# A change to a kernel

A Trainium2 kernel in raw Bass for eight cores. Each change is traced through the code before it is run; then its result is given, and at the end why.

## The inputs

From the reference program:

~~~python
D_MODEL = 1024
BATCH = 1
SEQ = 512
DEPTH = 1
MEM_LEN = 256
MLA_HEADS = 8
MLA_NOPE_DIM = 64
MLA_ROPE_DIM = 32
MLA_V_DIM = 64
MLA_Q_LORA = 384
MLA_KV_LORA = 256
FOX_HEADS = 8
FOX_HEAD_DIM = 64
MEM_HEADS = 4
MEM_HEAD_DIM = 128
N_BRANCHES = 3
D_FF = 2816
BLOCK_Q = 128
ROPE_THETA = 10000.0
LN_EPS = 1e-5
RMS_EPS = 1e-6
DEEPNORM_ALPHA = (2.0 * DEPTH) ** 0.25
DEEPNORM_BETA = (8.0 * DEPTH) ** -0.25
MLA_W = MLA_HEADS * MLA_V_DIM
FOX_W = FOX_HEADS * FOX_HEAD_DIM
MEM_W = MEM_HEADS * MEM_HEAD_DIM
IN_COLS = MLA_Q_LORA + MLA_KV_LORA + MLA_ROPE_DIM + 3 * FOX_W + FOX_HEADS + MEM_W + N_BRANCHES * D_MODEL
kernel_name = "hybrid_mla_fox_memxattn_macaron_deepnorm"
_drawn_inputs = setup_inputs
def setup_inputs(seed: int = 0) -> dict:
    key = jax.random.key(seed)
    ks = jax.random.split(key, 32)
    L = DEPTH
    def nrm(k, shape, scale):
        return jax.random.normal(k, shape, jnp.float32) * scale
    x = nrm(ks[0], (BATCH, SEQ, D_MODEL), 1.0)
    mem = nrm(ks[1], (BATCH, MEM_LEN, D_MODEL), 1.0)
    start = jax.random.randint(ks[2], (BATCH, 1), 0, 1024, dtype=jnp.int32)
    positions = (start + jnp.arange(SEQ, dtype=jnp.int32)[None, :]).astype(jnp.int32)
    return {
        "x": x,
        "mem": mem,
        "positions": positions,
        "ln1_g": 1.0 + nrm(ks[3], (L, D_MODEL), 0.02),
        "ln1_b": nrm(ks[4], (L, D_MODEL), 0.02),
        "ffn1_w_in": nrm(ks[5], (L, D_MODEL, 2 * D_FF), D_MODEL ** -0.5),
        "ffn1_w_down": nrm(ks[6], (L, D_FF, D_MODEL), D_FF ** -0.5 * DEEPNORM_BETA),
        "w_in": nrm(ks[7], (L, D_MODEL, IN_COLS), D_MODEL ** -0.5),
        "b_gate": nrm(ks[8], (L, N_BRANCHES * D_MODEL), 0.01),
        "mla_q_norm": 1.0 + nrm(ks[9], (L, MLA_Q_LORA), 0.02),
        "mla_w_uq": nrm(ks[10], (L, MLA_Q_LORA, MLA_HEADS * (MLA_NOPE_DIM + MLA_ROPE_DIM)), MLA_Q_LORA ** -0.5),
        "mla_kv_norm": 1.0 + nrm(ks[11], (L, MLA_KV_LORA), 0.02),
        "mla_w_ukv": nrm(ks[12], (L, MLA_KV_LORA, MLA_HEADS * (MLA_NOPE_DIM + MLA_V_DIM)), MLA_KV_LORA ** -0.5),
        "fox_b_f": 2.0 + nrm(ks[13], (L, FOX_HEADS), 0.5),
        "mem_w_kv": nrm(ks[14], (L, D_MODEL, 2 * MEM_W), D_MODEL ** -0.5),
        "w_br_mla": nrm(ks[15], (L, MLA_W, D_MODEL), MLA_W ** -0.5),
        "w_br_fox": nrm(ks[16], (L, FOX_W, D_MODEL), FOX_W ** -0.5),
        "w_br_mem": nrm(ks[17], (L, MEM_W, D_MODEL), MEM_W ** -0.5),
        "w_out": nrm(ks[18], (L, D_MODEL, D_MODEL), D_MODEL ** -0.5 * DEEPNORM_BETA),
        "ln2_g": 1.0 + nrm(ks[19], (L, D_MODEL), 0.02),
        "ln2_b": nrm(ks[20], (L, D_MODEL), 0.02),
        "ffn2_w_in": nrm(ks[21], (L, D_MODEL, 2 * D_FF), D_MODEL ** -0.5),
        "ffn2_w_down": nrm(ks[22], (L, D_FF, D_MODEL), D_FF ** -0.5 * DEEPNORM_BETA),
        "ln3_g": 1.0 + nrm(ks[23], (L, D_MODEL), 0.02),
        "ln3_b": nrm(ks[24], (L, D_MODEL), 0.02),
    }
def setup_inputs(seed=0):
    import zlib
    import numpy as np
    out = dict(_drawn_inputs(seed))
    spreads = {}
    factors = {'ln1_g': 2.942,
     'b_gate': 34.779,
     'mla_q_norm': 8.0,
     'mla_kv_norm': 8.0,
     'fox_b_f': 3.046,
     'ln2_g': 2.806,
     'ln2_b': 2.919,
     'ln3_g': 8.443,
     'ln3_b': 8.278}
    for name, (base, spread) in spreads.items():
        noise = np.random.default_rng([zlib.crc32(name.encode()), seed]).standard_normal(out[name].shape)
        drawn = base * np.exp(spread * noise) if base else spread * noise
        out[name] = __import__('jax').numpy.asarray(drawn.astype(out[name].dtype))
    for name, factor in factors.items():
        out[name] = (out[name] * factor).astype(out[name].dtype)
    return out
~~~

## The kernel

This version passes the check below. Parts that the changes do not touch are left out, as marked.

~~~python
from contextlib import ExitStack
import numpy as np
import concourse.bass as bass
from concourse import mybir
F32 = mybir.dt.float32
F32R = mybir.dt.float32r
I32 = mybir.dt.int32
ALU = mybir.AluOpType
ACT = mybir.ActivationFunctionType
AX = mybir.AxisListType
CORES = 8
P = 128
S, D, M = 512, 1024, 256
OWN = S // CORES
KD = D // P
NT = S // P
FF = 2816
NF = FF // P
HEADS, MEM_HEADS = 8, 4
NOPE, ROPE, DV = 64, 32, 64
# ... lines 21 to 24 left out
ALPHA = 2.0 ** 0.25
LN_EPS, RMS_EPS = 1e-5, 1e-6
NEG = -1e30
NB = 512
# ... lines 29 to 57 left out
BLOCK_ORDER = ([("up1", 2 * NF), ("dn1", NF), ("mk", 4), ("mv", 4)]
# ... lines 59 to 69 left out
FROM, USED, USES = [], {}, {}
def use(name, blocks):
    USED[name], USES[name] = len(FROM), len(blocks)
# ... lines 73 to 99 left out
PAIR_OF = {USED[f"p{_p}{_f}"]: (_f - PLAIN, _p) for _f in range(PLAIN, NF) for _p in "abcd"}
# ... lines 101 to 106 left out
LOADS += range(USED["dn1"], len(FROM))
SPLIT = [n for name in USED for n in uses_of(name)
         if name in ("dn1", "uK0", "kf") or name[:3] in ("ckv", "fv_") or name[:2] in ("up", "pa", "pb", "pc", "pd", "mk", "mv", "fk")]
GROUPS = []
for _s in STEPS:
    if _s[0] in "LTVt":
        continue
    if _s[:3] == "fv_":
        GROUPS += [f"fv{t}" for t in range(NT)] if _s == "fv_0" else []
# ... lines 116 to 120 left out
BANK = {g: i % 4 for i, g in enumerate(GROUPS)}
BY_VECTOR = {g for g in GROUPS if g in ("cqF", "fv3") or g[:2] in ("uV", "br") or g[0] in "gb"}
def ordinals(names):
    return {g: i + 1 for i, g in enumerate(names)}
# ... lines 125 to 128 left out
def shape_constants():
# ... lines 130 to 132 left out
    c[:, P + OWN:2 * P + OWN] = 1.0
    c[:, 2 * P + OWN:3 * P + OWN] = 0.5 * np.tile(np.eye(OWN), (2, 2))
    s = c[:, 3 * P + OWN:]
    half = ROPE // 2
    inv = (10000.0 ** (-np.arange(half, dtype=np.float64) / half)).astype(np.float32)
    s[NOPE:NOPE + half, 0] = inv
    s[NOPE + half:NOPE + ROPE, 0] = inv
    s[NOPE:NOPE + half, 1] = -1.0
    s[NOPE + half:NOPE + ROPE, 1] = 1.0
# ... lines 142 to 147 stand in the diff
    query = OWN * core + np.arange(P) % OWN
    mask = np.where(token[None, :] <= query[:, None], 0.0, NEG).astype(np.float32)
    seen = (token < OWN * (core + 1)).astype(np.float32)
    return mask, seen
def layer_program(nc, xT, x, memT, positions, weights, consts, mask_in, seen_in, ones_in, gate_bias, q_norm, kv_norm,
                  forget_bias, ln1_g, ln1_b, ln2_g, ln2_b, ln3_g, ln3_b, out):
    with ExitStack() as ctx:
        base = (nc.sbuf_base + 31) // 32 * 32
        limit = nc.sbuf_usable_end
# ... lines 157 to 171 left out
        xhi = at("xhi", [P, KD, S], F32R, 80)
        xlo = at("xlo", [P, KD, S], F32R, 96)
        hhi = at("hhi", [P, RING, S], F32R, 112)
        hlo = at("hlo", [P, RING, S], F32R, 120)
        silu = at("silu", [P, 2, S], F32, 128)
        X = at("X", [P, NT, D], F32, 80)
        own = X[:, 0, 0:NB]
        res = at("res", [P, 2, D], F32, 96)
        memstage = at("memstage", [P, KD, M], F32, 48)
        lng = at("lng", [P, D], F32, 32)
        lnb = at("lnb", [P, D], F32, 36)
        merged = at("merged", [P, NB], F32, 82)
        Kmla = at("Kmla", [P, HEADS, S], F32, 84)
        Vmla = at("Vmla", [P, NT, S], F32, 100)
        gates = at("gates", [P, 3, NB], F32, 108)
        mk = at("mk", [P, MEM_HEADS, M], F32, 140)
        mv = at("mv", [P, 2, 512], F32, 144)
        Vfox = at("Vfox", [P, NT, S], F32, 122)
        branch = at("branch", [P, NB], F32, 130)
# ... lines 191 to 202 left out
        ident, stacked = cst[:, 0:P], cst[:, P:P + OWN]
        ones, halves_mean = cst[:, P + OWN:2 * P + OWN], cst[:, 2 * P + OWN:3 * P + OWN]
        small = cst[:, 3 * P + OWN:]
        params = at("norm_gains_and_forget_bias", [P, 8], F32, 138 + CONSTS / 256)
        moments = at("moments", [P, 24], F32, 138 + (CONSTS + 8) / 256)
        stats = moments[:, 0:12].rearrange("p (a b) -> p a b", b=6)
        mvar, rstd = moments[:, 12:14], moments[:, 14:16]
# ... lines 210 to 233 left out
        q_sb = at("q_sb", [P, NB], F32, 177)
# ... lines 235 to 239 left out
        ln2 = [at(f"ln2_{i}", [P, NB], F32, 155 + 2 * i) for i in range(2)]
        ln3 = [at(f"ln3_{i}", [P, NB], F32, (130, 146)[i]) for i in range(2)]
        res2 = at("res2", [P, NB], F32, 140)
        x2 = at("x2", [P, NB], F32, 142)
        alpha_ident = at("alpha_ident", [P, P], F32, 152)
        halves_off = at("halves_off_mean", [P, P], F32, 152.5)
        ident_r = at("ident_r", [P, P], F32R, 148)
        res3_hi, res3_lo = at("res3_hi", [P, NB], F32R, 140), at("res3_lo", [P, NB], F32R, 144)
        x3 = at("x3", [P, NB], F32, 144)
# ... lines 249 to 251 left out
        ua = at("ua", [P, 2, NB], F32, 38)
        hid = at("hid", [P, 2, NB], F32, 42)
# ... lines 254 to 264 left out
        HI = [at(f"whi_{i}", [P, 1024], F32R, o) for i, o in enumerate((0, 4, 8, 12, 116))]
# ... lines 266 to 273 left out
        LATE = USED["dn1"] + 6
        def raw_places(n):
            if n in PAIR_OF:
                i, part = PAIR_OF[n]
                if part in "cd":
                    return [f"r{1 + i % 2}" if part == "c" else f"d{i % 2}"]
                return [f"x{4 + (part == 'b')}" if i == 0 else f"s{2 * ((i - 1) % 3) + (part == 'b')}"]
# ... lines 281 to 325 left out
        for n in SPLIT:
            if n >= FIRST:
                slots = [4] if FROM[n] in MEMORY else range(4 if n < USED["cq"] else 2)
                hi_place[n], hi_before[n] = oldest(slots, hi_place, lambda c: 0)
        ps = ctx.enter_context(nc.psum_tensor("ps", [P, 8, NB], F32))
        def sem(name):
            return ctx.enter_context(nc.semaphore(name))
        w_raw = {c: sem(f"w_raw_{c}") for c in raw_at}
        combo_sum, combo_hi, combo_lo = (sem(f"combo_{n}") for n in ("sum", "hi", "lo"))
        w_sums, p1_out, u2_out, u3_out = sem("w_sums"), sem("p1_out"), sem("u2_out"), sem("u3_out")
# ... lines 336 to 342 stand in the diff
        gb_in = [sem(f"gb_in{i}") for i in range(3)]
        x_hi, x_lo, zeroed = sem("x_hi"), sem("x_lo"), sem("zeroed")
        first_in = [sem(f"first_in{i}") for i in range(len(CHUNKS))]
        first_hi, first_lo = sem("first_hi"), sem("first_lo")
        silu_done, h_done, hs_hi, hs_lo = sem("silu_done"), sem("h_done"), sem("hs_hi"), sem("hs_lo")
        mT_hi, mT_lo = sem("mT_hi"), sem("mT_lo")
        y_done, ln_v, ln_sd = sem("y_done"), sem("ln_v"), sem("ln_sd")
        t_done, t_hi, t_lo = sem("t_done"), sem("t_hi"), sem("t_lo")
        mem_ev = sem("mem_ev")
        grp_done, ev_act, ev_vec = sem("grp_done"), sem("ev_act"), sem("ev_vec")
        rms_v, cq_n = sem("rms_v"), sem("cq_n")
        ck_v, ck_n, ck_hi, ck_lo = sem("ck_v"), sem("ck_n"), sem("ck_hi"), sem("ck_lo")
        tab_v, tab_s, fg_s, fg_v, rot = (sem(n) for n in ("tab_v", "tab_s", "fg_s", "fg_v", "rot"))
        k_rope = sem("k_rope")
        s_done, masked, mx_done, ex_done = sem("s_done"), sem("masked"), sem("mx_done"), sem("ex_done")
        rc_done, pn_done, pt_done, pt_ev = sem("rc_done"), sem("pn_done"), sem("pt_done"), sem("pt_ev")
        pv_done, o_ev = sem("pv_done"), sem("o_ev")
        gate_t, mg_v, own_moved, alpha_v = sem("gate_t"), sem("mg_v"), sem("own_moved"), sem("alpha_v")
        mt_done, mt_act, mt_vec = sem("mt_done"), sem("mt_act"), sem("mt_vec")
        n2_v, n2_mean, n2_sd, res3_v = sem("n2_v"), sem("n2_mean"), sem("n2_sd"), sem("res3_v")
        x2_done, x2_act, x2_vec = sem("x2_done"), sem("x2_act"), sem("x2_vec")
        ht_done, ht_ev = sem("ht_done"), sem("ht_ev")
        n3_v, n3_mean, n3_sd = sem("n3_v"), sem("n3_mean"), sem("n3_sd")
        low_by_pool = {n: USED["dn1"] < n < USED["cq"] for n in SPLIT}
# ... lines 367 to 372 left out
        def wait_group(eng, g):
            if g in NO_BLOCK:
                eng.wait_ge(grp_done, NO_BLOCK[g])
            else:
                name = {"uV3": "uK0", "fv3": "fv_3"}.get(g, g + "_1" if g[0] == "g" else g)
                eng.wait_ge(w_used, last_of(name) + 1)
# ... lines 379 to 402 left out
        HALF = (slice(0, S // 2), slice(S // 2, S))
        Z_AB, Z2, Z5 = (0, 2), 3, 1
        def zone(bank):
            return ps[:, bank, HALF[0]]
        blk = ctx.enter_context(nc.Block())
        @blk.sync
        def _(sp):
            def load(n):
                if n == LATE:
                    sp.wait_ge(w_used, USED["dn1"])
                if n == K_FREE:
                    sp.wait_ge(hs_lo, 8)
                    sp.dma_start(lng[:], ln1_g.partition_broadcast(P)).then_inc(ln1_in, 16)
                    sp.dma_start(lnb[:], ln1_b.partition_broadcast(P)).then_inc(ln1_in, 16)
                elif n == V_FREE:
                    sp.wait_ge(w_used, last_of("dn1") + 1)
                elif n == A_FIRST:
                    sp.wait_ge(t_done, NT)
                elif n == E_FREE:
                    sp.wait_ge(pv_done, 2)
                    wait_emptied(sp, "uV3")
                    sp.wait_ge(rot, 8)
                    sp.wait_ge(f_rows, 16 * 4)
                    sp.wait_ge(k_rope, 16)
                elif n == A_FREE:
                    sp.wait_ge(pv_done, 6)
                elif n in range(X_FREE, X_FREE + 8, 2):
                    sp.wait_ge(w_used, USED["fv_0"] + (n - X_FREE) // 2 + 1)
                elif n == X_FREE + 8:
                    sp.wait_ge(w_used, last_of("fv_3") + 1)
                elif n == P_FREE:
                    sp.wait_ge(pv_done, len(PAIRS))
                if raw_before[n] >= 0:
                    sp.wait_ge(w_used, raw_before[n] + 1)
                sp.dma_start(raw_of(n), weights[FROM[n], :, 0:WIDTH.get(n, 1024)]).then_inc(w_raw[raw_place[n]], 16)
            xk = xT.rearrange("(k p) n -> p k n", p=P)
            for i, (k, k_end) in enumerate(CHUNKS):
                sp.dma_start(xstage[:, k:k_end, :], xk[:, k:k_end, :]).then_inc(x_in[i], 16)
                if i >= 2:
                    first_blocks(sp, i)
# ... lines 443 to 445 left out
            sp.dma_start(cst[:], consts).then_inc(c_in, 16)
            sp.dma_start(mask[:], mask_in).then_inc(k_in, 16)
            with nc.allow_non_contiguous_dma(reason="small per-feature parameters"):
                sp.dma_start(params[:, 0:KQ], q_norm.rearrange("(c p) -> p c", p=P)).then_inc(k_in, 16)
                sp.dma_start(params[:, KQ:KQ + KKV], kv_norm.rearrange("(c p) -> p c", p=P)).then_inc(k_in, 16)
                sp.dma_start(params[0:HEADS, 5:6], forget_bias.rearrange("(p a) -> p a", a=1)).then_inc(k_in, 16)
            sp.dma_start(seen[0:HEADS, :], seen_in.partition_broadcast(HEADS)).then_inc(tab_in, 16)
            late = LOADS.index(USED["dn1"] + 14)
            for n in LOADS[early:late]:
                load(n)
                if n == USED[f"pb{PLAIN + 1}"]:
                    sp.dma_start(memstage[:], memT.rearrange("(k p) n -> p k n", p=P)).then_inc(mem_in, 16)
# ... lines 458 to 465 stand in the diff
            sp.dma_start(out[:, 0:NB], x3[LOW, :]).then_inc(y_out, 16)
            sp.wait_ge(y_out, 16 * 2)
        @blk.gpsimd
        def _(pool):
            nc.gpsimd.memset(zeros[:], 0.0).then_inc(zeroed, 1)
            for n in SPLIT[FIRST:]:
                if low_by_pool[n]:
                    pool.wait_ge(w_hi, highs[n])
                    nc.gpsimd.tensor_tensor(parts_of(n)[1][:], RAW[raw_place[n]][:], parts_of(n)[0][:].bitcast(F32),
                                            ALU.subtract).then_inc(w_lo_pool, 1)
# ... lines 476 to 482 stand in the diff
                by_halves(gates[:, i, :], gate_bias[br * D:(br + 1) * D], gb_in[i])
            pool.wait_ge(w_used, K_LAST)
            pool.dma_start(Kfox[NOPE + 1:NOPE + 2, :, :], ones_in[None]).then_inc(f_rows, 16)
            pool.dma_start(Qfox[NOPE:NOPE + 1, :, :], ones_in[None, :, 0:OWN]).then_inc(f_rows, 16)
            pool.wait_ge(rot, 4)
            pool.wait_ge(w_used, USED["uK0"])
            pool.dma_start(Kmla[NOPE:QK_MLA, :, :],
                           kf[NOPE:QK_MLA, :].unsqueeze(1).broadcast_to([ROPE, HEADS, S])).then_inc(k_rope, 16)
            pool.wait_ge(fg_v, 4)
# ... lines 492 to 496 left out
            pool.wait_ge(w_used, USED["a0"])
# ... lines 498 to 500 left out
        def _(act):
            upto = [FIRST]
            def high(n):
                i, part = PAIR_OF.get(n, (0, "a"))
                if part == "a":
                    wait_raw(act, n)
                else:
                    act.wait_ge(w_sums, 4 * i + SUMS_BEFORE[part])
                if hi_before[n] >= 0:
                    act.wait_ge(w_used, hi_before[n] + 1)
# ... lines 511 to 523 left out
            def load_table(func):
                nc.scalar.activation(unused, small[:, 2:3], func)
            R = slice(NOPE, QK_MLA)
            def hidden_part(f):
                act.wait_ge(h_done, f + 1)
                if f >= RING:
                    act.wait_ge(w_used, USED["dn1"] + f - RING + 1)
# ... lines 531 to 535 left out
            for i, (k, k_end) in enumerate(CHUNKS):
                cols = slice(k * P, k_end * P)
                act.wait_ge(x_in[i], 16)
                copy(xhi[:, k:k_end, :], xstage[:, k:k_end, :]).then_inc(x_hi, 1)
# ... lines 540 to 542 left out
            def mem_empty(dst, src, name):
                act.wait_ge(w_used, USED[name] + 1)
# ... lines 545 to 547 left out
            def silu_of(f):
                if f < PLAIN:
                    act.wait_ge(w_used, USED[f"up{f}"] + 1)
                    if f >= 2:
                        act.wait_ge(h_done, f - 1)
                    nc.scalar.activation(silu[:, f % 2, :], ps[:, 2 * (f % 2), :], ACT.Silu).then_inc(silu_done, 1)
                else:
                    act.wait_ge(c12, f - PLAIN + 1)
                    nc.scalar.activation(silu[:, f % 2, :], silu[:, f % 2, :], ACT.Silu).then_inc(silu_done, 1)
# ... lines 557 to 567 left out
            for f in range(PLAIN, NF):
# ... lines 569 to 572 left out
                copy(P1s[:], zone(Z_AB[f % 2])).then_inc(p1_out, 1)
# ... lines 574 to 579 left out
                copy(U2s[f % 2][:], zone(Z_AB[f % 2])).then_inc(u2_out, 1)
# ... lines 581 to 592 left out
                act.wait_ge(w_used, USED[f"pd{f}"] + 1)
                if i:
                    act.wait_ge(c22, i)
                copy(U3s[:], zone(Z_AB[f % 2])).then_inc(u3_out, 1)
                highs_after(USED[f"pd{f}"], USED["cq"])
            silu_of(NF - 1)
            act.wait_ge(c_in, 16)
            act.wait_ge(tab_v, 8)
            nc.scalar.activation(sines[R, :], angle[R, :], ACT.Sin, scale=small[R, 1:2]).then_inc(tab_s, 1)
            nc.scalar.activation(turned_abs[R, :], angle[R, :], ACT.Abs).then_inc(tab_s, 1)
            act.wait_ge(tab_s, 2)
            nc.scalar.activation(cosines[R, :], turned_abs[R, :], ACT.Sin, scale=-1.0,
                                 bias=small[R, 4:5]).then_inc(tab_s, 1)
            load_table(ACT.Sqrt)
            for f in range(RING, NF):
                hidden_part(f)
                highs_after(USED["dn1"] + f - RING, USED["cq"])
# ... lines 610 to 616 stand in the diff
                    copy(xq[:], turned(0)[:, :, LOW])
                copy(x1hi[:, :, t * P:(t + 1) * P], turned(t)).then_inc(t_hi, 1)
            deviation(P, ln_v, 3, ln_sd)
            deviation(P, ln_v, 9, ln_sd)
            turn_high(0)
            turn_high(1)
            deviation(P, ln_v, 15, ln_sd)
            def empty(g, dst, src, scale=None):
                wait_group(act, g)
                copy(dst, src, scale).then_inc(ev_act, 1)
# ... lines 627 to 629 left out
            for st in STEPS:
# ... lines 631 to 635 left out
                elif st in ("mq", "fq"):
                    if st == "mq":
                        deviation(P, ln_v, 21, ln_sd)
# ... lines 639 to 645 left out
                elif st == "kf":
                    wait_group(act, st)
                    act.wait_ge(k_in, 16 * 4)
                    nc.scalar.activation(kf[0:HEADS, :], ps[0:HEADS, bank, :], ACT.Identity,
                                         bias=params[0:HEADS, 5:6]).then_inc(fg_s, 1)
                    copy(kf[R, :], ps[R, bank, :]).then_inc(ev_act, 1)
                elif st == "ssq":
                    wait_group(act, st)
                    nc.scalar.activation(rq[:], ps[:, bank, 0:OWN], ACT.Sqrt, scale=1.0 / QL,
                                         bias=small[:, 3:4]).then_inc(ev_act, 1)
                elif st == "ssk":
                    wait_group(act, st)
                    nc.scalar.activation(rk[:], ps[:, bank, :], ACT.Sqrt, scale=1.0 / KVL,
                                         bias=small[:, 3:4]).then_inc(ev_act, 1)
# ... lines 660 to 665 left out
                    nc.scalar.activation(fsum[0:HEADS, :], fsum[0:HEADS, :], ACT.Ln, bias=1.0).then_inc(fg_s, 1)
# ... lines 667 to 685 left out
                elif st[:3] == "fv_":
                    if st == "fv_3":
                        for t in range(NT - 1):
                            empty(f"fv{t}", Vfox[:, t, :], ps[:, BANK[f"fv{t}"], :])
                elif st == "uV1":
                    act.wait_ge(t_done, NT)
                    copy(own[HIGH, :], X[LOW, 0, NB:D]).then_inc(own_moved, 1)
                elif st[0] == "L":
# ... lines 694 to 700 left out
                    nc.scalar.activation(prob[:, a % 2, 0:pair_keys(kind)], src, ACT.Exp, bias=nmax[:, a % 2:a % 2 + 1],
# ... lines 702 to 723 left out
            def deviation_of_halves(v, done):
                act.wait_ge(v, 4)
                nc.scalar.activation(rstd[:, 0:1], var, ACT.Sqrt, bias=small[:, 2:3]).then_inc(done, 1)
# ... lines 727 to 742 left out
            load_table(ACT.Sqrt)
            deviation_of_halves(n3_v, n3_sd)
            act.wait_ge(n3_v, 8)
            act.dma_start(out[:, NB:D], x3[HIGH, :]).then_inc(y_out, 16)
        @blk.vector
        def _(dve):
            upto = [sum(n < USED["cq"] for n in SPLIT)]
            def low(n):
                if not low_by_pool[n]:
# ... lines 752 to 754 left out
                    nc.vector.tensor_tensor(parts_of(n)[1][:], RAW[raw_place[n]][:], parts_of(n)[0][:].bitcast(F32),
                                            ALU.subtract).then_inc(w_lo_vec, 1)
# ... lines 757 to 760 left out
            def rest(dst, src, hi):
                return nc.vector.tensor_tensor(dst, src, hi.bitcast(F32), ALU.subtract)
            R = slice(NOPE, QK_MLA)
# ... lines 764 to 766 left out
            def rotary_angles(stage):
# ... lines 768 to 774 left out
                if stage == 0:
                    dve.wait_ge(tab_in, 32)
                    dve.wait_ge(c_in, 16)
                    nc.vector.tensor_scalar(angle[R, :], pos[R, :], small[R, 0:1], None, ALU.mult).then_inc(tab_v, 1)
                    dve.wait_ge(tab_v, 1)
                    nc.vector.tensor_scalar(turns[R, :], angle[R, :], 0.5 / np.pi, magic, ALU.mult, ALU.add
                                            ).then_inc(tab_v, 1)
                    dve.wait_ge(tab_v, 2)
                    nc.vector.tensor_scalar(turns[R, :], turns[R, :], magic, None, ALU.subtract).then_inc(tab_v, 1)
                    return
                for n in (2 * stage - 2, 2 * stage - 1):
                    dve.wait_ge(tab_v, 3 + n)
                    nc.vector.scalar_tensor_tensor(angle[R, :], turns[R, :], -parts[n], angle[R, :], ALU.mult,
                                                   ALU.add).then_inc(tab_v, 1)
# ... lines 789 to 792 left out
            def combo_sums():
                b11, b12 = xstage[:, 0:4, HALF[0]], xstage[:, 0:4, HALF[1]]
                b21, b22 = xstage[:, 4:8, HALF[0]], xstage[:, 4:8, HALF[1]]
                nc.vector.tensor_tensor(COMBO["T1"][:], b12, b11, ALU.subtract).then_inc(combo_sum, 1)
                nc.vector.tensor_tensor(COMBO["T3"][:], b22, b12, ALU.subtract).then_inc(combo_sum, 1)
                low(FIRST)
                dve.wait_ge(combo_sum, 1)
                nc.vector.tensor_tensor(COMBO["T2"][:], b22, COMBO["T1"][:], ALU.subtract).then_inc(combo_sum, 1)
                dve.wait_ge(combo_sum, 3)
                nc.vector.tensor_tensor(COMBO["T4"][:], b21, COMBO["T2"][:], ALU.subtract).then_inc(combo_sum, 1)
# ... lines 803 to 808 left out
            def pair_sums(f, part):
# ... lines 810 to 813 left out
                if part == 0:
                    wait_raw(dve, USED[f"pa{f}"])
                    wait_raw(dve, USED[f"pb{f}"])
                    if i >= 2:
                        dve.wait_ge(w_used, USED[f"pd{f - 2}"] + 1)
                    nc.vector.tensor_tensor(d[:], a[:, 0:512], b[:, 0:512], ALU.subtract).then_inc(w_sums, 1)
                    nc.vector.tensor_tensor(c[:, 512:1024], b[:, 0:512], b[:, 512:1024], ALU.add).then_inc(w_sums, 1)
                elif part == 1:
                    dve.wait_ge(w_sums, 4 * i + 2)
                    nc.vector.tensor_tensor(c[:, 0:512], c[:, 512:1024], a[:, 0:512], ALU.subtract).then_inc(w_sums, 1)
                else:
                    dve.wait_ge(w_sums, 4 * i + 3)
                    nc.vector.tensor_tensor(b[:, 0:512], a[:, 512:1024], c[:, 0:512], ALU.subtract).then_inc(w_sums, 1)
            def join_11(f):
                dve.wait_ge(p1_out, f - PLAIN + 1)
                dve.wait_ge(w_used, USED[f"pa{f}"] + 1)
                nc.vector.tensor_tensor(silu[:, f % 2, HALF[0]], P1s[:], zone(Z2), ALU.add).then_inc(c11, 1)
            def join_22(f):
                dve.wait_ge(u3_out, f - PLAIN + 1)
                nc.vector.tensor_tensor(h[:, f, HALF[1]], U3s[:], zone(Z5), ALU.add).then_inc(c22, 1)
            def join_12(f):
                dve.wait_ge(p3_done, f - PLAIN + 1)
                dve.wait_ge(u2_out, f - PLAIN + 1)
                nc.vector.tensor_tensor(silu[:, f % 2, HALF[1]], U2s[f % 2][:], zone(Z5), ALU.add).then_inc(c12, 1)
            def hidden(f):
# ... lines 839 to 851 stand in the diff
                dve.wait_ge(x_hi, i + 1)
                rest(xlo[:, k:k_end, :], xstage[:, k:k_end, :], xhi[:, k:k_end, :]).then_inc(x_lo, 1)
                dve.wait_ge(first_hi, i + 1)
                rest(LO_FIRST[:, :, cols], RAW_FIRST[:, :, cols], HI_FIRST[:, :, cols]).then_inc(first_lo, 1)
            combo_sums()
            hidden(0)
            hidden(1)
            for part in range(3):
                pair_sums(PLAIN, part)
            low(USED[f"pa{PLAIN}"])
            for i in range(len(COMBO)):
                combo_low(i)
            for f in range(PLAIN, NF):
# ... lines 865 to 882 left out
                if f > PLAIN:
                    hidden(f - 1)
                low(USED[f"pb{f}"])
                if f == MEM_AFTER - 1:
                    dve.wait_ge(w_used, USED[f"pb{PLAIN}"] + 1)
                    dve.wait_ge(mT_hi, 1)
                    rest(mTlo[:], memstage[:], mThi[:]).then_inc(mT_lo, 1)
                elif 9 <= f < 12:
                    rotary_angles(f - 9)
                elif f > MEM_AFTER + 8 and f - MEM_AFTER - 9 < RING:
                    hidden_rest(f - MEM_AFTER - 9)
            low(USED["dn1"])
# ... lines 895 to 900 stand in the diff
                r = res[:, t % 2, :]
                y = ps[:, 2 * t:2 * t + 2, :].rearrange("p a n -> p (a n)")
                if t < NT - 1:
# ... lines 904 to 922 stand in the diff
                dve.wait_ge(t_hi, t + 1)
                rest(x1lo[:, :, t * P:(t + 1) * P], turned(t), x1hi[:, :, t * P:(t + 1) * P]).then_inc(t_lo, 1)
            norm(0); norm(1); turn_low(0); turn_low(1)
            norm(2); norm(3); turn_low(2); turn_low(3)
            dve.wait_ge(k_in, 16 * 4)
            swap = [(k + ROPE // 2) % ROPE for k in range(ROPE)]
            def rotate(v, t, sin, cos, first):
                if first:
                    dve.wait_ge(rot, first)
                nc.vector.stream_shuffle(t, v, swap).then_inc(rot, 1)
                dve.wait_ge(rot, first + 1)
                nc.vector.tensor_tensor(t, t, sin, ALU.mult).then_inc(rot, 1)
                nc.vector.tensor_tensor(v, v, cos, ALU.mult).then_inc(rot, 1)
                dve.wait_ge(rot, first + 3)
                nc.vector.tensor_tensor(v, v, t, ALU.add).then_inc(rot, 1)
            H8 = slice(0, HEADS)
            for st in STEPS:
                bank = BANK.get(st)
                if st[:3] == "ckv":
                    j = int(st[3])
                    wait_emptied(dve, st)
                    nc.vector.tensor_tensor(csq[:, j, :], craw[:, j, :], craw[:, j, :], ALU.mult).then_inc(ck_v, 1)
                    if j == KKV - 1:
                        dve.wait_ge(ck_v, KKV)
                        nc.vector.tensor_tensor(csq[:, 0, :], csq[:, 0, :], csq[:, 1, :], ALU.add).then_inc(ck_v, 1)
                elif st == "cqF":
# ... lines 949 to 952 left out
                    nc.vector.tensor_tensor(cTsq[:], cT[:], cT[:], ALU.mult).then_inc(rms_v, 1)
                elif st == "ssq":
# ... lines 955 to 957 left out
                    for k in range(KQ):
                        nc.vector.scalar_tensor_tensor(cT[:, k, :], cT[:, k, :], params[:, k:k + 1], rq[:], ALU.mult,
                                                       ALU.mult).then_inc(cq_n, 1)
                elif st == "ssk":
# ... lines 962 to 964 left out
                    for k in range(KKV):
                        nc.vector.scalar_tensor_tensor(craw[:, k, :], craw[:, k, :], params[:, KQ + k:KQ + k + 1], rk[:],
                                                       ALU.mult, ALU.mult).then_inc(ck_n, 1)
# ... lines 968 to 970 left out
                elif st == "V1":
# ... lines 972 to 979 left out
                    nc.vector.scalar_tensor_tensor(fneg[H8, :], kf[H8, :], 0.0, fsum[H8, :], ALU.min,
                                                   ALU.subtract).then_inc(fg_v, 1)
                    dve.wait_ge(fg_v, 1)
                    nc.vector.tensor_tensor_scan(fsum[H8, :], seen[H8, :], fneg[H8, :], 0.0, ALU.mult,
                                                 ALU.add).then_inc(fg_v, 1)
                    dve.wait_ge(fg_v, 2)
                    nc.vector.tensor_scalar(fneg[H8, 0:OWN], fsum[H8, 0:OWN], -1.0, None, ALU.mult).then_inc(fg_v, 1)
                    nc.vector.tensor_scalar(fneg[H8, OWN:S], fsum[H8, OWN:S], fsum[H8, S - 1:S], -1.0,
                                            ALU.subtract, ALU.mult).then_inc(fg_v, 1)
# ... lines 989 to 992 left out
                elif st == "fk3":
                    dve.wait_ge(s_done, 6)
                    nc.vector.tensor_scalar(alpha_ident[:], ident, ALPHA, None, ALU.mult).then_inc(alpha_v, 1)
                    nc.vector.tensor_tensor(halves_off[:], ident, halves_mean, ALU.subtract).then_inc(alpha_v, 1)
                elif st == "fv_3":
                    wait_group(dve, "fv3")
                    nc.vector.tensor_copy(Vfox[:, NT - 1, :], ps[:, BANK["fv3"], :]).then_inc(ev_vec, 1)
                elif st[0] == "g" and st[-1] == "1":
# ... lines 1001 to 1003 left out
                    nc.vector.tensor_tensor(gates[:, i, :], gates[:, i, :], ps[:, BANK[st[:2]], :],
                                            ALU.add).then_inc(ev_vec, 1)
                elif st[:2] == "br":
# ... lines 1007 to 1014 left out
                    for part, cols in enumerate([slice(0, NB)] if i < 2 else COLUMN_HALVES):
                        nc.vector.scalar_tensor_tensor(dst[:, cols], gates[:, i, cols], 1.0, ps[:, bank, cols], ALU.add,
                                                       ALU.mult).then_inc(mg_v if i == 2 and part == 0 else ev_vec, 1)
                    if i == 1:
                        wait_emptied(dve, st)
                        nc.vector.tensor_tensor(merged[:], merged[:], branch[:], ALU.add).then_inc(mg_v, 1)
                elif st[0] == "L":
# ... lines 1022 to 1027 left out
                    if kind != "mem":
                        if a >= 2:
                            dve.wait_ge(pt_done, a - 1)
                        nc.vector.tensor_tensor(prob[:, a % 2, :], src, mask[:], ALU.add).then_inc(masked, 1)
                        dve.wait_ge(masked, a - 1)
                        src = prob[:, a % 2, :]
                    nc.vector.tensor_reduce(nmax[:, c], src, AX.X, ALU.max, negate=True).then_inc(mx_done, 1)
# ... lines 1035 to 1037 left out
                    nc.vector.tensor_scalar(prob[:, a % 2, 0:n], prob[:, a % 2, 0:n], rinv[:, c], None,
                                            ALU.mult).then_inc(pn_done, 1)
# ... lines 1040 to 1042 left out
            nc.vector.tensor_scalar(mT[:, 4:8, :], ps[:, 6, 0:4 * OWN].rearrange("p (k q) -> p k q", q=OWN), 0.5, None,
                                    ALU.mult).then_inc(mt_vec, 1)
            def own_norm(g, gain, bias, dst, v, mean, sd, p_in):
                y = ps[:, BANK[g], :]
                wait_group(dve, g)
                nc.vector.bn_stats(stats[:, 0, :], y).then_inc(v, 1)
                dve.wait_ge(v, 1)
                nc.vector.bn_aggr(mvar, moments[:, 0:6]).then_inc(v, 1)
# ... lines 1051 to 1053 left out
                nc.vector.scalar_tensor_tensor(var, delta, delta, both[:, 1:2], ALU.mult, ALU.add).then_inc(v, 1)
                dve.wait_ge(p_in, 16 * 4)
                nc.vector.scalar_tensor_tensor(res2[:], y, both[:, 0:1], gain[:], ALU.subtract, ALU.mult).then_inc(v, 1)
                dve.wait_ge(sd, 1)
                nc.vector.reciprocal(rstd[:, 0:1], rstd[:, 0:1]).then_inc(v, 1)
                dve.wait_ge(v, 6)
                for cols in COLUMN_HALVES:
                    nc.vector.scalar_tensor_tensor(dst[:, cols], res2[:, cols], rstd[:, 0:1], bias[:, cols], ALU.mult,
                                                   ALU.add).then_inc(v, 1)
# ... lines 1063 to 1066 left out
            nc.vector.tensor_copy(ident_r[:], ident).then_inc(res3_v, 1)
            nc.vector.tensor_scalar(res3_hi[:], x2[:], ALPHA, None, ALU.mult).then_inc(res3_v, 1)
            dve.wait_ge(res3_v, 2)
            nc.vector.scalar_tensor_tensor(res3_lo[:], x2[:], ALPHA, res3_hi[:].bitcast(F32), ALU.mult,
                                           ALU.subtract).then_inc(res3_v, 1)
            for j, w in enumerate(UP2_CHUNKS):
# ... lines 1073 to 1076 left out
                nc.vector.scalar_tensor_tensor(hid[:, j % 2, 0:w], ua[:, j % 2, 0:w], 0.5, ps[:, BANK[f"b{j}"], 0:w],
                                               ALU.mult, ALU.mult).then_inc(ev_vec, 1)
            own_norm("dn2", *ln3, x3, n3_v, n3_mean, n3_sd, ln3_in)
        @blk.tensor
        def _(pe):
            mm = nc.tensor.matmul
# ... lines 1083 to 1091 left out
            def feature_block(n, bank, xs, width=S):
# ... lines 1093 to 1095 left out
                ins.then_inc(w_used, 1)
            def own_columns(ns, lhs, width, bank, k0=0, chunks=None, fresh=True):
                for i, n in enumerate(ns):
                    wait_raw(pe, n)
                    k = k0 + i
                    for half, rows in enumerate((LOW, HIGH)):
                        ins = mm(ps[rows, bank, 0:width], lhs[:, k, :], raw_of(n)[:, half * width:(half + 1) * width],
                                 start=fresh and k == 0, stop=k == (chunks or len(ns)) - 1)
                    ins.then_inc(w_used, 1)
            def own_chunks(ns, lhs, width, bank):
                for i, n in enumerate(ns):
                    wait_raw(pe, n)
                    for half, rows in enumerate((LOW, HIGH)):
                        ins = mm(ps[rows, bank, 0:width], lhs[:, 2 * i + half, :],
                                 raw_of(n)[:, half * width:(half + 1) * width],
                                 start=i == 0, stop=i == len(ns) - 1)
                    ins.then_inc(w_used, 1)
            pe.wait_ge(zeroed, 1)
            for _ in range(6):
                mm(ps[:, 7, 0:M], zeros[:, 0:P], zeros[:], start=True, stop=True)
            for i, (k, k_end) in enumerate(CHUNKS):
                pe.wait_ge(x_lo, i + 1)
                pe.wait_ge(first_lo, i + 1)
                for n in range(FIRST):
                    for kk in range(k, k_end):
                        ins = feature_part(n, kk, n, (xhi, xlo))
                    if k_end == KD:
                        ins.then_inc(w_used, 1)
# ... lines 1124 to 1128 left out
            def memory_values(j):
                n = USED[f"mv{j}"]
                wait_low(pe, n)
                for k in range(2):
                    for kb in range(2):
                        for i, (mp, w) in enumerate(passes((mThi, mTlo), parts_of(n))):
                            ins = mm(ps[:, 6 + kb, :], mp[:, 2 * j + k, kb * P:(kb + 1) * P], weights_of(w, NB)[:, k, :],
                                     start=j == 0 and k == 0 and i == 0, stop=j == 3 and k == 1 and i == 2)
                ins.then_inc(w_used, 1)
            xs = [xhi, xlo]
            FACTOR = {"B11": [x_[:, 0:4, HALF[0]] for x_ in xs], "B21": [x_[:, 4:8, HALF[0]] for x_ in xs],
                      "B22": [x_[:, 4:8, HALF[1]] for x_ in xs]}
            FACTOR |= {k: [COMBO_HI[k], COMBO_LO[k]] for k in COMBO}
            def product(n, half, factor, bank, fresh=False):
                for k in range(KD // 2):
                    for i, (w, xp) in enumerate(passes(parts_of(n), FACTOR[factor])):
                        w_k = w[:, half * 512:(half + 1) * 512].rearrange("p (k m) -> p k m", m=P)[:, k, :]
                        ins = mm(zone(bank), w_k, xp[:, k, :], start=fresh and k == 0 and i == 0,
                                 stop=k == KD // 2 - 1 and i == 2, skip_group_check=not fresh)
# ... lines 1148 to 1152 left out
            def fourth_product(f):
                pe.wait_ge(u3_out, f - PLAIN + 1)
                product(USED[f"pb{f}"], 1, "T4", Z_AB[f % 2]).then_inc(w_used, 1)
            def products(f):
                i, mine = f - PLAIN, Z_AB[f % 2]
# ... lines 1158 to 1163 left out
                product(a, 1, "B21", Z2, fresh=True).then_inc(w_used, 1)
# ... lines 1165 to 1176 left out
                product(c, 1, "T1", Z5, fresh=True).then_inc(w_used, 1)
                wait_low(pe, d)
                pe.wait_ge(u2_out, i + 1)
                product(d, 0, "T3", mine).then_inc(w_used, 1)
            for f in range(FIRST // 2, NF):
                if f < PLAIN:
                    pe.wait_ge(h_done, f - 1)
                    for ab in range(2):
                        feature_block(USED[f"up{f}"] + ab, 2 * (f % 2) + ab, (xhi, xlo))
                else:
                    products(f)
                if MEM_AFTER <= f < MEM_AFTER + 4:
                    memory_keys(f - MEM_AFTER)
                elif MEM_AFTER + 4 <= f < MEM_AFTER + 8:
                    memory_values(f - MEM_AFTER - 4)
            def token_block(n, f, t, start, stop):
# ... lines 1193 to 1199 stand in the diff
                for k in range(KD):
# ... lines 1201 to 1223 stand in the diff
                for f in range(NF - RING, NF):
                    n = USED["dn1"] + f
                    if t == 0:
                        pe.wait_ge(hs_lo, f + 1)
                        wait_low(pe, n)
                    ins = token_block(n, f, t, False, f == NF - 1)
                    if t == NT - 1:
                        ins.then_inc(w_used, 1)
                    elif f == NF - 1:
# ... lines 1233 to 1235 left out
            def folds(src, size, count, bank):
                for i in range(count):
                    half = i % 2 if size is None else 0
                    if size is None:
                        o = ps[64 * half:64 * half + 64, bank, (i // 2) * OWN:(i // 2 + 1) * OWN]
# ... lines 1241 to 1244 left out
                    ins = mm(o, src[:, cols], stacked, start=True, stop=True)
# ... lines 1246 to 1254 left out
            for st in STEPS:
# ... lines 1256 to 1260 left out
                elif st in ("cq", "mq", "fq"):
                    own_chunks(uses_of(st), xq, QL if st == "cq" else NB, bank)
                elif st[0] == "g":
                    if st[-1] == "0":
                        free_bank(st[:2])
                    own_columns(uses_of(st), xq, NB, BANK[st[:2]], 4 * int(st[-1]), KD)
                elif st[:3] == "ckv" or st[:2] == "fk" or st == "kf":
                    if st == "ckv0":
                        pe.wait_ge(t_lo, NT)
# ... lines 1270 to 1279 left out
                elif st == "uqF":
                    wait_emptied(pe, "uq")
                    for i in range(HEADS // 2):
                        ins = nc.tensor.transpose(ps[0:QK_MLA, bank, i * P:(i + 1) * P],
                                                  uq_sb[:, i * QK_MLA:(i + 1) * QK_MLA], ident)
                    ins.then_inc(grp_done, 1)
                elif st == "ssq":
                    pe.wait_ge(rms_v, 1)
                    for k in range(KQ):
                        ins = mm(ps[:, bank, 0:OWN], ones, cTsq[:, k, :], start=k == 0, stop=k == KQ - 1)
                    ins.then_inc(grp_done, 1)
                elif st == "ssk":
                    pe.wait_ge(ck_v, KKV + 1)
                    mm(ps[:, bank, :], ones, csq[:, 0, :], start=True, stop=True).then_inc(grp_done, 1)
# ... lines 1294 to 1296 left out
                elif st[:2] == "uK":
                    p = int(st[2])
                    pe.wait_ge(ck_lo, 1)
                    for k in range(KKV):
                        n = USED["uK0"] + k
                        wait_low(pe, n)
                        for i, (w, c) in enumerate(passes(parts_of(n), (ckhi, cklo))):
                            ins = mm(ps[:, bank, :], weights_of(w, P)[:, p, :], c[:, k, :],
                                     start=k == 0 and i == 0, stop=k == KKV - 1 and i == 2)
                    ins.then_inc(grp_done, 1)
                elif st[:2] == "uV":
                    t = int(st[2])
                    for k in range(KKV):
                        n = USED["uK0"] + k
                        for i, (c, w) in enumerate(passes((ckhi, cklo), parts_of(n))):
                            ins = mm(ps[:, bank, :], c[:, k, t * P:(t + 1) * P], weights_of(w, NB)[:, 1, :],
                                     start=k == 0 and i == 0, stop=k == KKV - 1 and i == 2)
                        if t == NT - 1:
                            ins.then_inc(w_used, 1)
                    if t < NT - 1:
                        ins.then_inc(grp_done, 1)
                elif st[:3] == "fv_":
# ... lines 1319 to 1321 left out
                    for t in range(NT):
# ... lines 1323 to 1331 left out
                    ins.then_inc(w_used, 1)
# ... lines 1333 to 1418 left out
            def average_moments(v, mean):
                pe.wait_ge(v, 2)
                mm(ps[:, 6, 0:2], halves_mean, mvar, start=True, stop=True)
                mm(ps[:, 6, 2:3], halves_off[:], mvar[:, 0:1], start=True, stop=True).then_inc(mean, 1)
            average_moments(n2_v, n2_mean)
            pe.wait_ge(o_ev, len(PAIRS))
            for half in range(2):
                pe.wait_ge(n2_v, 7 + half)
# ... lines 1427 to 1491 left out
        for half in range(2):
# ... lines 1493 to 1543 left out
~~~

## The check

Each version is built for the chip and then run in the instruction-level simulator with its race detector on. The run must end, and the outputs must be finite and agree with the reference within bounds. A version can fail by a data race, a semaphore race, a deadlock, NaN or inf, wrong values, a read of memory that it has not written, or a refusal by the build. The simulator fills memory that was never written with NaN and refuses most reads of bytes that still belong to an earlier tile.

## Change 1, to the kernel above

~~~diff
--- before.py
+++ after.py
@@ -142,6 +142,7 @@
     s[:, 2] = LN_EPS
     s[:, 3] = RMS_EPS
     s[:, 4] = np.pi / 2
+    s[:, 5] = LN_EPS / ALPHA ** 2
     return c
 def causal_constants(core):
     token = (np.arange(S) + OWN * core) % S
@@ -336,7 +337,7 @@
         p1_done, p3_done, p6_done, c11, c12, c22 = sem("p1_done"), sem("p3_done"), sem("p6_done"), sem("c11"), sem("c12"), sem("c22")
         w_hi, w_lo_pool, w_lo_vec, w_used = sem("w_hi"), sem("w_lo_pool"), sem("w_lo_vec"), sem("w_used")
         x_in = [sem(f"x_in{i}") for i in range(len(CHUNKS))]
-        xt_in = [sem(f"xt_in{t}") for t in range(NT)]
+        x_added, ident_done = sem("x_added"), sem("ident_done")
         c_in, k_in, mem_in = sem("c_in"), sem("k_in"), sem("mem_in")
         ln1_in, ln2_in, ln3_in = sem("ln1_in"), sem("ln2_in"), sem("ln3_in")
         tab_in, f_rows, y_out = sem("tab_in"), sem("f_rows"), sem("y_out")
@@ -458,8 +459,6 @@
                 if n == USED[f"pb{PLAIN + 2}"]:
                     sp.wait_ge(w_used, FIRST)
                     sp.dma_start(pos[NOPE:QK_MLA, :], positions.partition_broadcast(ROPE)).then_inc(tab_in, 16)
-            for t in range(NT):
-                sp.dma_start(X[:, t, :], x[t * P:(t + 1) * P, :]).then_inc(xt_in[t], 16)
             for n in LOADS[late:]:
                 load(n)
             sp.wait_ge(n3_v, 8)
@@ -476,7 +475,7 @@
             def by_halves(dst, src, s):
                 for half, rows in enumerate((LOW, HIGH)):
                     pool.dma_start(dst[rows, :], src[half * NB:(half + 1) * NB].partition_broadcast(OWN)).then_inc(s, 16)
-            pool.wait_ge(w_used, USED["dn1"])
+            pool.wait_ge(x_added, 1)
             for i, br in enumerate(GATE_ORDER):
                 if i == 2:
                     pool.wait_ge(w_used, last_of("dn1") + 1)
@@ -610,7 +609,7 @@
             act.wait_ge(c_in, 16)
             def deviation(q, src_sem, count, done):
                 act.wait_ge(src_sem, count)
-                nc.scalar.activation(rstd[0:q, 0:1], mvar[0:q, 1:2], ACT.Sqrt, bias=small[0:q, 2:3]).then_inc(done, 1)
+                nc.scalar.activation(rstd[0:q, 0:1], mvar[0:q, 1:2], ACT.Sqrt, bias=small[0:q, 5:6]).then_inc(done, 1)
             def turn_high(t):
                 act.wait_ge(t_done, t + 1)
                 if t == 0:
@@ -839,13 +838,13 @@
                 dve.wait_ge(silu_done, f + 1)
                 if f < PLAIN:
                     dve.wait_ge(w_used, USED[f"up{f}"] + 2)
-                    nc.vector.scalar_tensor_tensor(h[:, f, :], silu[:, f % 2, :], 0.5, ps[:, 2 * (f % 2) + 1, :],
+                    nc.vector.scalar_tensor_tensor(h[:, f, :], silu[:, f % 2, :], 0.5 / ALPHA, ps[:, 2 * (f % 2) + 1, :],
                                                    ALU.mult, ALU.mult).then_inc(h_done, 1)
                 else:
                     dve.wait_ge(w_used, USED[f"pb{f}"] + 1)
-                    nc.vector.scalar_tensor_tensor(h[:, f, HALF[0]], silu[:, f % 2, HALF[0]], 0.5, zone(Z_AB[f % 2]),
+                    nc.vector.scalar_tensor_tensor(h[:, f, HALF[0]], silu[:, f % 2, HALF[0]], 0.5 / ALPHA, zone(Z_AB[f % 2]),
                                                    ALU.mult, ALU.mult)
-                    nc.vector.scalar_tensor_tensor(h[:, f, HALF[1]], silu[:, f % 2, HALF[1]], 0.5, h[:, f, HALF[1]],
+                    nc.vector.scalar_tensor_tensor(h[:, f, HALF[1]], silu[:, f % 2, HALF[1]], 0.5 / ALPHA, h[:, f, HALF[1]],
                                                    ALU.mult, ALU.mult).then_inc(h_done, 1)
             for i, (k, k_end) in enumerate(CHUNKS):
                 cols = slice(k * P, k_end * P)
@@ -895,6 +894,8 @@
             join_22(NF - 1)
             join_12(NF - 1)
             hidden(NF - 1)
+            dve.wait_ge(c_in, 16)
+            nc.vector.tensor_copy(ident_r[:], ident).then_inc(ident_done, 1)
             for f in range(RING, NF):
                 hidden_rest(f)
             def norm(t):
@@ -904,19 +905,16 @@
                     dve.wait_ge(y_done, t + 1)
                 else:
                     dve.wait_ge(w_used, last_of("dn1") + 1)
-                dve.wait_ge(xt_in[t], 16)
                 dve.wait_ge(ln1_in, 32)
                 if t:
                     dve.wait_ge(ln_v, 6 * t)
-                nc.vector.scalar_tensor_tensor(r, X[:, t, :], ALPHA, y, ALU.mult, ALU.add).then_inc(ln_v, 1)
-                dve.wait_ge(ln_v, 6 * t + 1)
-                nc.vector.bn_stats(stats[:, 0, :], r[:, 0:NB])
-                nc.vector.bn_stats(stats[:, 1, :], r[:, NB:D]).then_inc(ln_v, 1)
+                nc.vector.bn_stats(stats[:, 0, :], y[:, 0:NB])
+                nc.vector.bn_stats(stats[:, 1, :], y[:, NB:D]).then_inc(ln_v, 2)
                 dve.wait_ge(ln_v, 6 * t + 2)
                 nc.vector.bn_aggr(mvar, moments[:, 0:12]).then_inc(ln_v, 1)
                 dve.wait_ge(ln_sd, t + 1)
                 nc.vector.reciprocal(rstd[:, 0:1], rstd[:, 0:1]).then_inc(ln_v, 1)
-                nc.vector.scalar_tensor_tensor(r, r, mvar[:, 0:1], lng[:], ALU.subtract, ALU.mult).then_inc(ln_v, 1)
+                nc.vector.scalar_tensor_tensor(r, y, mvar[:, 0:1], lng[:], ALU.subtract, ALU.mult).then_inc(ln_v, 1)
                 dve.wait_ge(ln_v, 6 * t + 5)
                 nc.vector.scalar_tensor_tensor(X[:, t, :], r, rstd[:, 0:1], lnb[:], ALU.mult, ALU.add).then_inc(ln_v, 1)
             def turn_low(t):
@@ -1193,7 +1191,8 @@
                 for i, (hp, w) in enumerate(passes((hhi, hlo), parts_of(n))):
                     for half in range(2):
                         ins = mm(ps[:, 2 * t + half, :], hp[:, f % RING, t * P:(t + 1) * P],
-                                 w[:, half * NB:(half + 1) * NB], start=start and i == 0, stop=stop and i == 2)
+                                 w[:, half * NB:(half + 1) * NB], start=start and i == 0, stop=stop and i == 2,
+                                 skip_group_check=True)
                 return ins
             def turn_tile(t):
                 pe.wait_ge(ln_v, 6 * (t + 1))
@@ -1201,23 +1200,35 @@
                     ins = nc.tensor.transpose(ps[:, 2 * t + k // 4, (k % 4) * P:(k % 4 + 1) * P],
                                               X[:, t, k * P:(k + 1) * P], ident)
                 ins.then_inc(t_done, 1)
+            def add_x(t):
+                for half in range(2):
+                    for k in range(4):
+                        for i, part in enumerate((xhi, xlo)):
+                            ins = mm(ps[:, 2 * t + half, k * P:(k + 1) * P], part[:, 4 * half + k, t * P:(t + 1) * P],
+                                     ident_r[:], start=k == 0 and i == 0, stop=False, skip_group_check=True)
+                return ins
             pe.wait_ge(mem_ev, 6)
+            pe.wait_ge(ident_done, 1)
+            for t in (2, 3):
+                add_x(t)
             for f in range(2):
                 pe.wait_ge(hs_lo, f + 1)
                 wait_low(pe, USED["dn1"] + f)
                 for t in (2, 3):
-                    token_block(USED["dn1"] + f, f, t, f == 0, False)
+                    token_block(USED["dn1"] + f, f, t, False, False)
                 if f == 0:
                     third_product(NF - 1)
                     fourth_product(NF - 1)
             pe.wait_ge(h_done, NF)
+            add_x(0)
+            add_x(1).then_inc(x_added, 1)
             for f in range(NF - RING):
                 n = USED["dn1"] + f
                 if f >= 2:
                     pe.wait_ge(hs_lo, f + 1)
                     wait_low(pe, n)
                 for t in (0, 1) if f < 2 else range(NT):
-                    ins = token_block(n, f, t, f == 0, False)
+                    ins = token_block(n, f, t, False, False)
                 ins.then_inc(w_used, 1)
             pe.wait_ge(c_in, 16)
             for t in range(NT):
~~~

### Trace

1. The hunks in order.
 - `shape_constants`: `s[:, 5] = LN_EPS / ALPHA ** 2`.
 - Semaphores: the `xt_in` list goes, `x_added` and `ident_done` come.
 - Sync: four DMAs of `x` into `X` go.
 - Pool: the wait before the gate loads moves from `w_used` to `x_added` 1.
 - Scalar: `deviation` takes its bias from `small` column 5.
 - Vector `hidden`: factor 0.5 becomes `0.5 / ALPHA`, three places.
 - Vector: after `hidden(NF - 1)`, a wait on `c_in` and a copy `ident` to `ident_r`, which increments `ident_done`.
 - Vector `norm`: the residual add goes, statistics read `y` in PSUM, `ln_v` rises by 2 on the second `bn_stats`.
 - Tensor: `token_block` gains `skip_group_check`; `add_x` is new; a wait is added before the first down-projection loop and calls before both loops, whose first blocks lose their start flag.

2. Algebra. Before, the normalised value was ALPHA·x + F with LN_EPS. Now it is x + F/ALPHA with LN_EPS/ALPHA². The second is the first divided by ALPHA, variance and epsilon both divided by ALPHA², so the quotient is the same. In `hidden` each element gets the factor once: for f ≥ PLAIN, `HALF[0]` and `HALF[1]` have one instruction each. `deviation_of_halves` keeps column 2 with unscaled data. The width of `small` is set by `CONSTS`, on an omitted line.

3. `add_x` indices. Stationary `part[:, 4 * half + k, t * P:(t + 1) * P]` is [feature, token]; `lhsT.T @ ident` is [token, feature], placed in bank 2t+half, columns 128k to 128k+127. For t=3, half=1, k=3 this is feature block 7, bank 7, columns 384 to 511. That matches `y`'s layout. Both operands are F32R.

4. Could the start flag spoil a neighbour? At k=0, i=0 the flag clears the written-bits of the whole bank, as the Trainium skill's PSUM page states. Then k=0, i=1 adds; k=1, i=0 finds clear bits and overwrites; i=1 adds; likewise k=2, 3. All 512 columns end set, so `token_block(..., False, False)` adds to x. Products for NF-1 use zones in banks 0 to 3 while `add_x(2)`, `add_x(3)` hold banks 4 to 7. The bits are right.

5. `ln_v` for t=0: 2 after statistics, 3 after `bn_aggr`, 4 reciprocal, 5 the product, 6 the write of `X`. `deviation` waits 3, 9, 15, 21, and `turn_tile` waits 6(t+1); t=3 gives 20, 21, 22, 23, 24. These agree. The skill's overview says compute semaphores increment by 1; whether the builder refuses a 2 on a vector instruction is not shown, and that page's words leave a small risk.

6. Overlays. `X` occupies 80 to 96 KiB, over `xhi`; `res` 96 to 104 and `gates` 108 to 114, over `xlo`. `norm(0)` writes only after `y_done` 1, and every `add_x` precedes that in tensor order; matmuls complete in program order by the tensor page. The first two gate loads wait on `x_added`, set by the last matmul of `add_x(1)`. The slot of `LATE`, freed at `w_used` = `USED["dn1"]` before `add_x(0)` reads, is on omitted lines, as is what holds 148 KiB when `ident_r` is first written early.

7. In `norm`, `scalar_tensor_tensor(r, y, mvar[:, 0:1], lng[:], ...)` has one PSUM tensor, legal for VectorE. The mean was written by `bn_aggr`, and the wait on `ln_sd` (ACT after `ln_v` 3) lies between. `turn_tile(t)` rewrites banks 2t and 2t+1 only after 6(t+1).

8. The new wait `pe.wait_ge(ident_done, 1)`: who supplies it, and what does that need? The one increment is `nc.vector.tensor_copy(ident_r[:], ident).then_inc(ident_done, 1)`. On the vector queue it follows, in order, `join_22(NF - 1)`, `join_12(NF - 1)`, `hidden(NF - 1)` and a wait on `c_in`. The queue's waits are passed in order, so the copy needs all of those passed.

9. What does `hidden(NF - 1)` need, with NF-1 = 21? It is past PLAIN, so `dve.wait_ge(w_used, USED["pb21"] + 1)`. The block pb21 is released by `product(USED[f"pb{f}"], 1, "T4", Z_AB[f % 2]).then_inc(w_used, 1)` in `fourth_product(21)`. The printed call of `fourth_product(NF - 1)` stands in the `if f == 0:` of the tensor loop `for f in range(2)`, after `token_block` for t=2, 3.

10. Could the count reach `USED["pb21"] + 1` without that product? `fourth_product(f)` waits on `u3_out` f-PLAIN+1, which the scalar engine increments after `w_used` ≥ `USED["pd{f}"] + 1`. So pd's release must come before pb's, and pb stands after pd in the count; were it earlier, the old kernel would itself have stuck. The count is one per block in use order, so the value needed includes pb21's own increment. Memory keys and values are issued inside the earlier loop, at f up to MEM_AFTER+7, and add nothing later. Later increments of `w_used` come from down-projection blocks, behind the same tensor queue.

11. Where does the tensor queue stand? After the `products` loop: `pe.wait_ge(mem_ev, 6)`, then `pe.wait_ge(ident_done, 1)`, then `add_x(2)`, `add_x(3)`, then the loop holding `third_product(21)` and `fourth_product(21)`. Thus tensor waits for `ident_done`; vector cannot increment it until `hidden(21)` has passed; `hidden(21)` waits for `fourth_product(21)`, not yet issued by tensor. `join_12(21)` also waits on `p3_done`, very likely raised by `third_product(21)`, whose body is omitted.

12. Is there another way out? In the old code the same stretch of the tensor queue, apart from the waits inside `third_product(21)` and `fourth_product(21)`, waited only on `mem_ev`, `hs_lo` 1 and 2 and low parts for dn1. The `hs_lo` values came from `hidden_rest` calls with f - MEM_AFTER - 9 < RING inside the vector loop, ahead of `hidden(21)`. `ident_done` has no such early supplier, and no other line increments it. The second copy into `ident_r`, near the end, increments `res3_v`. The cycle is closed.

13. Weighing. The cycle of steps 8 to 12 needs no timing: it stops the kernel on every schedule, before `add_x` runs once. The early write at 148 KiB is behind `hidden(21)` and never runs; the `LATE` slot question needs `w_used` = `USED["dn1"]`, also never reached. The increment by 2 is a lesser chance of a build refusal. The forecast is a deadlock between tensor and vector.

Verdict before the run: it deadlocks (chance of passing: 3 in 100).

### Result

The version deadlocked.

~~~text
DeadlockException: Deadlock detected!
simulate(): machine quiescent with 5 timeline(s) still parked — deadlock:
  Core 0: DVE waits for PE, PE waits for DVE.
  Core 0: DVE is stuck at I-2313 (EventSemaphore, just before kernel.py:836): p3_done (Sem152) is 18 and must be >= 19. PE I-4817 (Matmult, kernel.py:1144) would add 1, but comes 60 instructions after I-4757, where PE is stuck.
  Core 0: PE is stuck at I-4757 (EventSemaphore, just before kernel.py:1207): ident_done (Sem167) is 0 and must be >= 1. DVE I-2321 (TensorCopy, kernel.py:898) would add 1, but comes 8 instructions after I-2313, where DVE is stuck.
  Core 0: PL is stuck at I-662 (EventSemaphore, just before kernel.py:473): w_hi (Sem157) is 89 and must be >= 90. ACT I-1267 (Activation, kernel.py:510) would add 1, but comes 14 instructions after I-1253, where ACT is stuck; 31 more instructions would add to it.
  Core 0: SP is stuck at I-360 (EventSemaphore, just before kernel.py:438): w_used (Sem160) is 89 and must be >= 90. PE I-4830 (Matmult, kernel.py:1144) would add 1, but comes 73 instructions after I-4757, where PE is stuck; 164 more instructions would add to it.
  Core 0: ACT is stuck at I-1253 (EventSemaphore, just before kernel.py:555): c12 (Sem155) is 18 and must be >= 19. DVE I-2315 (TensorTensor, kernel.py:836) would add 1, but comes 2 instructions after I-2313, where DVE is stuck.
~~~

## Trying a fix

Steps 8 to 11 found it: PE waits for `ident_done` (0, needs 1) before `third_product(21)`, which would raise `p3_done` from 18 to 19 for DVE in `join_12(21)`. ACT at `c12`, SP and PL are downstream. A repair must put the copy's consumer after both products; a separate identity tile on dead `silu` space also avoids the unprinted users of 148 KiB.

~~~diff
--- before.py
+++ after.py
@@ -246,4 +246,5 @@
         halves_off = at("halves_off_mean", [P, P], F32, 152.5)
         ident_r = at("ident_r", [P, P], F32R, 148)
+        ident_x = at("ident_x", [P, P], F32R, 128)
         res3_hi, res3_lo = at("res3_hi", [P, NB], F32R, 140), at("res3_lo", [P, NB], F32R, 144)
         x3 = at("x3", [P, NB], F32, 144)
@@ -412,4 +413,5 @@
                 if n == LATE:
                     sp.wait_ge(w_used, USED["dn1"])
+                    sp.wait_ge(x_added, 1)
                 if n == K_FREE:
                     sp.wait_ge(hs_lo, 8)
@@ -896,5 +898,6 @@
             hidden(NF - 1)
             dve.wait_ge(c_in, 16)
-            nc.vector.tensor_copy(ident_r[:], ident).then_inc(ident_done, 1)
+            dve.wait_ge(h_done, NF)
+            nc.vector.tensor_copy(ident_x[:], ident).then_inc(ident_done, 1)
             for f in range(RING, NF):
                 hidden_rest(f)
@@ -1206,21 +1209,21 @@
                         for i, part in enumerate((xhi, xlo)):
                             ins = mm(ps[:, 2 * t + half, k * P:(k + 1) * P], part[:, 4 * half + k, t * P:(t + 1) * P],
-                                     ident_r[:], start=k == 0 and i == 0, stop=False, skip_group_check=True)
+                                     ident_x[:], start=t < 2 and k == 0 and i == 0, stop=False,
+                                     skip_group_check=True)
                 return ins
             pe.wait_ge(mem_ev, 6)
-            pe.wait_ge(ident_done, 1)
-            for t in (2, 3):
-                add_x(t)
             for f in range(2):
                 pe.wait_ge(hs_lo, f + 1)
                 wait_low(pe, USED["dn1"] + f)
                 for t in (2, 3):
-                    token_block(USED["dn1"] + f, f, t, False, False)
+                    token_block(USED["dn1"] + f, f, t, f == 0, False)
                 if f == 0:
                     third_product(NF - 1)
                     fourth_product(NF - 1)
             pe.wait_ge(h_done, NF)
-            add_x(0)
-            add_x(1).then_inc(x_added, 1)
+            pe.wait_ge(ident_done, 1)
+            for t in range(NT):
+                ins = add_x(t)
+            ins.then_inc(x_added, 1)
             for f in range(NF - RING):
                 n = USED["dn1"] + f
~~~

PE now issues both last products before it needs the identity, so DVE can finish `hidden(21)` and copy. Banks 4 to 7 are started by `token_block` and gain x later; banks 0 to 3 start in `add_x`. The extra wait at `LATE` keeps later loads off `xhi` and `xlo` while `add_x` reads. Risks: an unprinted tile over 128 KiB, an unprinted need for a block from `LATE` on, or a second fault. Passing is more likely than not. Chance of passing: 77 in 100.

The patched version passed the check.

The run confirms that the cycle is gone; the patched version was not run on a chip. One detail corrects the try: "must put the copy's consumer after both products" is too strong, since the copy itself waits only for `c_in` and could stand earlier on the vector queue. That the `p3_done` increment stands in `third_product` rests on a left-out line; the message shows only that a matmul issued in `product` would make it. The `LATE` wait and `ident_x` at 128 KiB guard against guessed overlays on left-out lines, untested alone. Given up is the early `add_x(2)`, `add_x(3)`; the `LATE` wait is more order than the cycle needs.

## Why change 1 failed

A wait at the head of an in-order queue holds everything behind it, so its supplier may need nothing from there; the rule comes from the message and the code. Before the change the tensor queue, up to `fourth_product(NF - 1)`, waited on nothing that vector supplies after `join_12(NF - 1)`. A chip would be harmed too: the Trainium skill's page on debugging hangs lists unsatisfiable semaphore waits as a cause, and this cycle needs no particular timing.

The trace in hindsight. The forecast was right and its cycle is real. Steps 8, 9 and 11 decided it, with the queue order on both sides; the message stops DVE one call earlier, in `join_12(NF - 1)`, at the wait on `p3_done` that step 11 also named.

Step 13 is also right that `w_used` does not reach `USED["dn1"]`. The count stays at 89, and PE I-4830, 13 instructions after I-4817, would make it 90. That fits the wait and the twelve matmuls of `fourth_product(NF - 1)`, which releases pb21, and by step 10 the blocks of dn1 come after pb21.

The increment by 2 raised no build refusal, and the patched version keeps it, as it keeps the `X`, `res` and `gates` overlays of step 6. That step's other two questions stay open after this run: the patched version does not write 148 KiB early, and it holds `LATE` until `x_added`.

To carry over. When a new semaphore makes one engine wait for another at a point in its queue, list every wait ahead of the new increment and check that none is supplied, directly or through other engines, by an instruction behind the new wait.
